# A change to a kernel

A Trainium2 kernel in raw Bass. Each change is traced through the code before it is run; then its result is given, and at the end why.

## The inputs

From the reference program:

~~~python
D_MODEL = 1024
BATCH = 1
SEQ = 512
DEPTH = 1
HEAD_DIM = 64
NSA_HEADS = 8
NSA_KV_GROUPS = 2
NSA_GROUP_SIZE = NSA_HEADS // NSA_KV_GROUPS
CMP_BLOCK = 32
CMP_STRIDE = 16
CMP_HIDDEN = 128
SEL_BLOCK = 64
SEL_TOP_N = 16
WINDOW = 512
Q_BLOCK = 128
FORCE_BONUS = 1.0e4
ROPE_THETA = 500000.0
ROPE_DIM = HEAD_DIM // 4
SGU_GROUPS = 4
SGU_CHUNK = 128
SGU_WIDTH = 512
SGU_GROUP_DIM = SGU_WIDTH // SGU_GROUPS
FFN_HIDDEN = -(-(8 * D_MODEL) // (3 * 256)) * 256
Q_WIDTH = NSA_HEADS * HEAD_DIM
KV_WIDTH = NSA_KV_GROUPS * HEAD_DIM
NSA_GATE_WIDTH = 3 * NSA_HEADS
MERGE_GATE_WIDTH = 2 * D_MODEL
IN_PROJ_WIDTH = Q_WIDTH + 6 * KV_WIDTH + NSA_GATE_WIDTH + 2 * SGU_WIDTH + MERGE_GATE_WIDTH
DEEPNORM_ALPHA = (2.0 * DEPTH) ** 0.25
DEEPNORM_BETA = (8.0 * DEPTH) ** -0.25
LN_EPS = 1e-5
NEG_INF = -1e30
kernel_name = "nsa_gmlp_hybrid_deepnorm"
~~~

The reference program's inputs, by name, type and shape:

~~~text
x: float32 [1, 512, 1024]
positions: int32 [1, 512]
w_in: float32 [1, 1024, 4376]
pe_ck: float32 [1, 32, 64]
w_ck1: float32 [1, 2048, 128]
w_ck2: float32 [1, 128, 64]
pe_cv: float32 [1, 32, 64]
w_cv1: float32 [1, 2048, 128]
w_cv2: float32 [1, 128, 64]
ln_sgu_g: float32 [1, 512]
ln_sgu_b: float32 [1, 512]
w_spatial: float32 [1, 4, 128, 128]
b_spatial: float32 [1, 4, 128]
w_branch_nsa: float32 [1, 512, 1024]
w_branch_sgu: float32 [1, 512, 1024]
w_out: float32 [1, 1024, 1024]
ln1_g: float32 [1, 1024]
ln1_b: float32 [1, 1024]
w_ffn_gate: float32 [1, 1024, 2816]
w_ffn_up: float32 [1, 1024, 2816]
w_ffn_down: float32 [1, 2816, 1024]
ln2_g: float32 [1, 1024]
ln2_b: float32 [1, 1024]
~~~

## The kernel

This version passes the check below. Parts that the changes do not touch are left out, as marked.

~~~python
def build_layer(nc, T):
    import math
    from contextlib import ExitStack
    import numpy as np
    import concourse.bass as bass
    from concourse import mybir
    fp32 = mybir.dt.float32
    f32r = mybir.dt.float32r
    i32 = mybir.dt.int32
    ALU = mybir.AluOpType
    ACT = mybir.ActivationFunctionType
    AX = mybir.AxisListType
    ds = bass.ds
    P = 128
    SEQ, D = T["x"].shape[1:]
    MT = SEQ // P
    KD = D // P
    DH = 64
    G, R = 2, 4
    PAIRS = R
    NCB = 31
    NB = 32
    STRIDE, BLOCK = 16, 32
    SG = 512
    F = T["w_ffn_gate"].shape[2]
    FT = F // P
# ... lines 27 to 29 left out
    ALPHA = 2.0 ** 0.25
# ... lines 31 to 40 left out
    N_MERGE = 2 * D // 256
    U_BRANCH = U_FILL0 + N_MERGE - 2
    U_OUT = U_BRANCH + 4
    U_FFN = U_OUT + 4
# ... lines 45 to 51 stand in the diff
    FILL_FIRST = 2
    x_d = T["x"][0].rearrange("(m p) c -> p m c", p=P)
    out_d = T["out"][0].rearrange("(m p) c -> p m c", p=P)
    w_in_d = T["w_in"][0].rearrange("(k p) n -> p k n", p=P)
    ck1_d = T["w_ck1"][0].rearrange("(j p) h -> p j h", p=P)
    cv1_d = T["w_cv1"][0].rearrange("(j p) h -> p j h", p=P)
    nsa_d = T["w_branch_nsa"][0].rearrange("(g k d) n -> g d k n", g=G, k=PAIRS)
    sgu_d = T["w_branch_sgu"][0].rearrange("(k p) n -> p k n", p=P)
    wout_d = T["w_out"][0].rearrange("(k p) n -> p k n", p=P)
    gate_d = T["w_ffn_gate"][0].rearrange("(k p) n -> p k n", p=P)
    up_d = T["w_ffn_up"][0].rearrange("(k p) n -> p k n", p=P)
    down_d = T["w_ffn_down"][0].rearrange("(f p) n -> p f n", p=P)
    def as_rows(v):
        return v.rearrange("n -> () n").broadcast_to([P, v.shape[0]])
# ... lines 66 to 71 left out
    with ExitStack() as ctx:
        def sb(name, shape, dt, scope=ctx):
            return scope.enter_context(nc.sbuf_tensor(name, shape, dt))
        def sem(name):
            return ctx.enter_context(nc.semaphore(name))
        stage0 = sb("stage0", [P, 2048], fp32)
        lent = ExitStack()
        stage1 = sb("stage1", [P, 2048], fp32, lent)
        lent.close()
        vs = sb("vs", [P, 2048], f32r)
        stage = (stage0, stage1)
        wh = sb("wh", [P, 2, 2048], f32r)
        wl = sb("wl", [P, 2, 2048], f32r)
        xh = sb("xh", [P, KD, SEQ], f32r)
        xl = sb("xl", [P, KD, SEQ], f32r)
        ath = sb("ath", [P, 4096], f32r)
        atl = sb("atl", [P, 4096], f32r)
# ... lines 89 to 134 left out
        vmv = sb("vmv", [P, MT, 2], fp32, first)
        vrs = sb("vrs", [P, 4, MT], fp32, first)
        first.close()
# ... lines 138 to 145 stand in the diff
        mix = sb("mix", [P, 4, 512], fp32, second)
        scrap = sb("scrap", [P, 1], fp32, second)
        part_sum = sb("part_sum", [P, 2, 256], fp32, second)
        early = ExitStack()
        sb("fact_before", [P, FT - 16, SEQ], fp32, early)
# ... lines 151 to 155 left out
        fact = sb("fact", [P, FT, SEQ], fp32, second)
# ... lines 157 to 197 left out
        sgh = att(ath, 0, 2048).rearrange("p (k s) -> p k s", k=4)
        sgl = att(atl, 0, 2048).rearrange("p (k s) -> p k s", k=4)
        hth = ath[:, :].rearrange("p (k s) -> p k s", k=KD)
        htl = atl[:, :].rearrange("p (k s) -> p k s", k=KD)
        late_h, late_l = ath[:, 0:2048], atl[:, 0:2048]
        def raw_quads(b, ks, f):
            return stage[b][:, :].rearrange("p (k n) -> p k n", k=8)[:, ks, P * f:P * f + P]
        K0, K1, K01 = slice(0, 4), slice(4, 8), slice(0, 8)
# ... lines 206 to 213 stand in the diff
            return t[:, 2 * q:2 * q + 2, :].rearrange("p a b -> p (a b)").rearrange("p (k c) -> p k c", c=256)
        def t_raw_quad(q):
            return t_quad(fact, 1 + q // 2) if q % 2 else t_quad(mix, q // 2)
        ah = xh[:, :, :].rearrange("p (r f) s -> p r f s", f=2)
        al = xl[:, :, :].rearrange("p (r f) s -> p r f s", f=2)
        ps = ctx.enter_context(nc.psum_tensor("ps", [P, 8, 512], fp32))
        PT0, O0, M0 = 2, 4, 6
        def ring(t, slot):
            return t[slot][:, :] if t is stage else t[:, slot, :]
        def w4(t, slot, n=512):
# ... lines 224 to 226 left out
        def w2d(t, slot):
            return ring(t, slot).rearrange("p (f n) -> p f n", f=2)
# ... lines 229 to 237 left out
        def late_count(u, slot):
            return 16 * (u - slot) + LATE[slot]
        w_arrived = [sem("w_arrived0"), sem("w_arrived1")]
        w_hi, w_lo, w_used = sem("w_hi"), sem("w_lo"), sem("w_used")
# ... lines 242 to 280 left out
        x2_arrived, ln_arrived = sem("x2_arrived"), sem("ln_arrived")
# ... lines 282 to 284 left out
        ffn_half, silu_ok, fact_ok = sem("ffn_half"), sem("silu_ok"), sem("fact_ok")
        t_raw, t_hi, t_lo = sem("t_raw"), sem("t_hi"), sem("t_lo")
# ... lines 287 to 293 stand in the diff
        stored = sem("stored")
        block = ctx.enter_context(nc.Block())
        STEPS = [(qt, g, pr, br) for qt in TILE_ORDER for g in range(G) for pr in range(2) for br in range(3)]
        N_STEPS = len(STEPS)
        SOFT_STEPS = [a for a in range(N_STEPS) if STEPS[a][3] < 2]
        SOFT = {a: s for s, a in enumerate(SOFT_STEPS)}
# ... lines 300 to 310 left out
        for v in range(N_FILL - 1):
            end = next(i for i in range(N_STEPS + 3) if fills_done(i + 1) >= 2 * v + 2)
# ... lines 313 to 325 left out
        def _(sp):
            def load(u, slot, parts, lo=None):
                sp.wait_ge(w_lo, u - 1 if lo is None else lo)
                for dst, src in parts:
                    sp.dma_start(dst, src).then_inc(w_arrived[slot], 16)
# ... lines 331 to 366 left out
            def nsa_rows(col):
                s = w4(stage, 0)
                return [(s[DH * g:DH * g + DH, :, :], nsa_d[g][:, :, ds(col, 512)]) for g in range(G)]
            load(U_BRANCH, 0, nsa_rows(0), U_BRANCH)
            sp.wait_ge(pv_done, N_STEPS)
            load(U_BRANCH + 1, 1, rows4(sgu_d, 1, 0, 0, 512))
            load(U_BRANCH + 2, 0, nsa_rows(512))
            load(U_BRANCH + 3, 1, rows4(sgu_d, 1, 0, 512, 512))
            sp.wait_ge(o_end, PAIRS)
            sp.dma_start(y[:, :, :], x_d).then_inc(x2_arrived, 16)
            with sp.Fori(0, 2) as c:
                for kh in range(2):
# ... lines 379 to 397 stand in the diff
                sp.dma_start(out_d[:, m, :], y[:, m, :]).then_inc(stored, 16)
            m = MT - 1
            for half in range(2):
                c = slice(512 * half, 512 * half + 512)
                sp.wait_ge(h_ok[half], MT + m + 1)
                sp.dma_start(out_d[:, m, c], y[:, m, c]).then_inc(stored, 16)
            sp.wait_ge(stored, 16 * (MT + 1))
        @block.gpsimd
        def _(pool):
# ... lines 407 to 471 left out
            for c, tok in ((0, tok_k), (1, tok_v)):
                step(pool.memset(flat[:, c, :, :, NCB:NB], 0.0))
                pool.wait_ge(tok, 4)
                for g in range(G):
                    src = tok2[:, c, g, :].rearrange("p (n j) -> p j n", j=8)
# ... lines 477 to 481 left out
                src = flat[:, c].rearrange("p j g n -> p (j g n)")
# ... lines 483 to 488 left out
            for br, v in ((0, kva[:, :, 3 * P:4 * P]), (1, kvb[:, :, P:2 * P])):
                for g in range(G):
                    src = v[:, :, DH * g:DH * g + DH]
                    hi = v_t[:, br, :, g, g, :]
# ... lines 493 to 508 left out
            def mix_first(n, b, again=True):
                pool.wait_ge(w_arrived[b], late_count(n + U_SEVEN, b))
                if again:
                    pool.wait_ge(quad_lo, 3 * n - 1)
                pool.tensor_tensor(quads(mix, 0), raw_quads(b, K0, 1), raw_quads(b, K1, 1),
                                   ALU.add).then_inc(mix_s1, 1)
            def mix_third(n, b):
                pool.wait_ge(mix_s4, n + 1)
                pool.tensor_tensor(quads(mix, 3), raw_quads(b, K0, 0), raw_quads(b, K0, 1),
                                   ALU.subtract).then_inc(mix_s3, 1)
            pool.wait_ge(second_neg, 1)
            pool.dma_start(second_l[:, :], stage[1][:, :], accum_op=ALU.add).then_inc(second_in, 16)
            pool.wait_ge(second_in, 16)
            pool.wait_ge(w_hi, U_FFN + 2)
            pool.wait_ge(w_lo, U_FFN + 1)
            pool.memset(scrap[:, :], 0.0).then_inc(w_lo, 1)
# ... lines 525 to 527 left out
            mix_first(1, 1)
            mix_third(1, 1)
            with pool.Fori(1, N_SEVEN // 2) as j:
# ... lines 531 to 536 stand in the diff
                came, count = arrived(u)
                act.wait_ge(w_arrived[came], count)
                act.wait_ge(w_used, u - 1)
                act.copy(wh[:, slot, 0:n], stage[came][:, 0:n]).then_inc(w_hi, 1)
            def late_split(u, slot):
                act.wait_ge(w_arrived[slot], 16 * (u - slot) + LATE[slot])
                act.wait_ge(w_used, u - 1)
                act.copy(wh[:, slot, :], stage[slot][:, :]).then_inc(w_hi, 1)
            def hi(dst, src):
                return act.copy(dst, src)
            for k in range(KD):
                act.wait_ge(xt_done, k + 1)
                hi(xh[:, k, :], ps[:, 4 + k % 4, :]).then_inc(xt_hi, 1)
                act.wait_ge(q_arrived[k], 16)
                hi(w4(wh, k // 4)[:, k % 4, :], w4(stage, k // 4)[:, k % 4, :]).then_inc(
                    quarter_hi if k % 4 < 3 else w_hi, 1)
            def take_rows(c, dst, n, m):
                act.wait_ge(rows_done, 3 * c + m + 1)
                act.copy(dst[:, m, :], ps[:, m, 0:n]).then_inc(raw_act, 1)
# ... lines 556 to 581 left out
            def operand_hi(t):
                act.wait_ge(tr_done, t + 1)
                bank = ps[:, 4 + t % 4, :]
                if t < 4:
                    for shifted in range(2):
                        for g in range(G):
                            of, to = rows_of(g), rows_of(g ^ shifted)
# ... lines 589 to 621 left out
            def hidden_hi(c):
                act.wait_ge(hid_tr, c + 1)
                src = ps[:, 2 + c, 256:256 + G * NB]
# ... lines 625 to 725 left out
            def split_to(dst, u, slot, used):
                act.wait_ge(w_arrived[slot], arrived(u)[1])
                act.wait_ge(w_used, used)
                act.copy(dst, stage[slot][:, :]).then_inc(w_hi, 1)
# ... lines 730 to 785 left out
            def silu_sums(n, f):
                act.wait_ge(sum_ok, 2 * n + f + 1)
                act.activation(hid_sg[:, f, :], hid_sg[:, f, :], ACT.Silu).then_inc(silu_ok, 1)
            def seven(n, b, begin=False, end=False):
                if not begin:
                    act.wait_ge(prod_read, 4 * n - 2)
                prod_out(n)
                if not end:
                    act.wait_ge(prod_done, 5 * n + 2)
                    raw_hi(n + 1, 1 - b)
                if not end:
                    act.wait_ge(prod_done, 5 * n + 3)
                    mix_hi(n + 1, 0)
                if b == 0:
                    silu_sums(n, 0)
                if not end:
                    act.wait_ge(prod_done, 5 * n + 5)
                    mix_hi(n + 1, 1)
                    last_hi(n + 1, 1 - b)
                if b == 0:
                    silu_sums(n, 1)
            act.wait_ge(w_used, U_SEVEN - 1)
            raw_hi(0, 0)
            mix_hi(0, 0)
# ... lines 810 to 847 stand in the diff
        def _(dve):
            step = Steps(dve, dve_step)
            def split(u, slot, n=2048):
                dve.wait_ge(w_hi, u + 1)
                dve.tensor_tensor(wl[:, slot, 0:n], stage[slot][:, 0:n], wh[:, slot, 0:n].bitcast(fp32),
                                  ALU.subtract).then_inc(w_lo, 1)
            def fill_split(u):
                dve.wait_ge(w_hi, u + 1)
                dve.tensor_tensor(wl[:, u % 2, :], stage[0][:, :], wh[:, u % 2, :].bitcast(fp32),
                                  ALU.subtract).then_inc(w_lo, 1)
            def lo(dst, src, h):
                return dve.tensor_tensor(dst, src, h.bitcast(fp32), ALU.subtract)
            for k in range(KD):
                dve.wait_ge(xt_hi, k + 1)
                lo(xl[:, k, :], ps[:, 4 + k % 4, :], xh[:, k, :]).then_inc(xt_lo, 1)
                if k % 4 < 3:
                    dve.wait_ge(quarter_hi, 3 * (k // 4) + k % 4 + 1)
                else:
                    dve.wait_ge(w_hi, k // 4 + 1)
                lo(w4(wl, k // 4)[:, k % 4, :], w4(stage, k // 4)[:, k % 4, :], w4(wh, k // 4)[:, k % 4, :]).then_inc(
# ... lines 868 to 885 left out
            def operand_lo(t):
                bank = ps[:, 4 + t % 4, :]
                if t < 4:
                    dve.wait_ge(op_hi, 4 * (t - 1))
                    for shifted in range(2):
                        for g in range(G):
                            of, to = rows_of(g), rows_of(g ^ shifted)
# ... lines 893 to 932 left out
            def hidden_lo(c):
                dve.wait_ge(hid_hi, c + 1)
                src = ps[:, 2 + c, 256:256 + G * NB]
# ... lines 936 to 1018 left out
            def first_fill(part):
                u, cols = U_FILL0 + 1, slice(*((0, 512), (512, 1024), (1024, 2048))[part])
# ... lines 1021 to 1024 left out
            def lo_quarter(u, quarter):
# ... lines 1026 to 1029 left out
                part = slice(512 * quarter, 512 * quarter + 512)
# ... lines 1031 to 1097 left out
            def split_to(dst, src_h, u, slot):
                dve.wait_ge(w_hi, u + 1)
                lo(dst, stage[slot][:, :], src_h).then_inc(w_lo, 1)
            def moments(m, half):
                return dve.bn_stats(stat[:, m, half, :], y[:, m, 512 * half:512 * half + 512])
            def add_rows(m, half, bank):
                ym = y[:, m, 512 * half:512 * half + 512]
                return dve.scalar_tensor_tensor(out=ym, in0=ym, scalar=ALPHA, in1=ps[:, bank, :], op0=ALU.mult,
                                                op1=ALU.add)
            def variance(m, groups=None):
                groups = stat[:, m, :, :] if groups is None else groups
                step(dve.bn_aggr(mv[:, m, :], groups.rearrange("p a b -> p (a b)")))
                dve.tensor_scalar(nrm[:, m, 0:1], mv[:, m, 1:2], EPS, None, ALU.add).then_inc(var_ok, 1)
            def ht_lo_of(m):
                dve.wait_ge(ht_hi, m + 1)
                lo(htl[:, :, P * m:P * m + P],
                   ps[:, 4 + 2 * (m % 2):6 + 2 * (m % 2), :].rearrange("p b (k t) -> p (b k) t", k=4),
                   hth[:, :, P * m:P * m + P]).then_inc(ht_lo, 1)
            def norm(k):
                ln, m = divmod(k, MT)
                v, root, r, t = [nrm[:, m, c:c + 1] for c in range(4)]
# ... lines 1119 to 1125 stand in the diff
                dve.wait_ge(sq_ok, k + 1)
                step.later(dve.reciprocal(r, root))
                at = step.n
                centre(1)
                dve.wait_ge(dve_step, at)
                step.later(dve.scalar_tensor_tensor(out=t, in0=r, scalar=v, in1=r, op0=ALU.mult, op1=ALU.mult))
# ... lines 1132 to 1134 left out
                step.later(dve.tensor_scalar(t, t, -0.5, 1.5, ALU.mult, ALU.add))
                at = step.n
                centre(3)
                dve.wait_ge(dve_step, at)
# ... lines 1139 to 1145 stand in the diff
            for m in range(MT):
                if m < 3:
                    dve.wait_ge(rows_done, 15 + m + 1)
                else:
                    dve.wait_ge(w_used, U_OUT + 2)
                add_rows(m, 0, m).then_inc(mg_lo, 1)
                dve.wait_ge(mg_lo, KD + m + 1)
                moments(m, 0)
            split(U_OUT + 3, 1)
            split_to(first_l[:, :], first_h[:, :], U_FFN, 0)
            dve.wait_ge(ln_arrived, 64)
            for m in range(MT):
                if m < 3:
                    dve.wait_ge(rows_done, 18 + m + 1)
                else:
                    dve.wait_ge(w_used, U_FFN)
                add_rows(m, 1, m).then_inc(mg_lo, 1)
# ... lines 1163 to 1217 left out
            def tile_half(n, b, f, half):
                cols = slice(256 * half, 256 * half + 256)
# ... lines 1220 to 1251 left out
            def fact_of(n, f):
                dve.wait_ge(silu_ok, n + f + 4)
                dve.wait_ge(sum_ok, 2 * n + f + 1)
                gt = fact[:, ds(n + 3 + f, 1), :]
                dve.tensor_tensor(gt, hid_sg[:, f:f + 1, :], gt, ALU.mult).then_inc(fact_ok, 1)
            def seven(n, b, begin=False):
                sum_11(n, b)
                mix_second(n + 1, 1 - b)
                raw_lo(n + 1, 1 - b)
                mix_fourth(n + 1, 1 - b)
                sums_shared(n, b, begin)
                mix_lo(n + 1, 0)
                sum_12(n, b)
                if b:
                    fact_of(n, 0)
                sum_22(n, b)
                mix_lo(n + 1, 1)
                sum_21(n, b)
                last_lo(n + 1, 1 - b)
                if b:
                    fact_of(n, 1)
            mix_second(0, 0)
            mix_fourth(0, 0)
            raw_lo(0, 0)
            mix_lo(0, 0)
# ... lines 1277 to 1336 stand in the diff
                pe.matmul(out, stationary, mh, start=start, stop=False)
                return pe.matmul(out, stationary, ml, start=False, stop=stop)
            def transpose(out, in_, k=P):
# ... lines 1340 to 1354 left out
            for k in range(KD):
# ... lines 1356 to 1362 left out
                for m in range(MT):
                    tok = slice(P * m, P * m + P)
# ... lines 1365 to 1370 left out
            def tokens(u, lh, ll, n, before, after=None):
                for kh in range(2):
                    pe.wait_ge(w_lo, u + kh + 1)
                    before(kh, None)
                    for m in range(MT):
                        before(kh, m)
                        for k in range(4):
                            kk = 4 * kh + k
                            tok = slice(P * m, P * m + P)
# ... lines 1380 to 1400 left out
            def operand(t):
# ... lines 1402 to 1411 left out
                for m in range(MT):
                    src = (kva[:, m, P * t:P * t + P] if t < 3 else
# ... lines 1414 to 1431 left out
            def compress(c, u):
                pe.wait_ge(w_lo, u + 1)
                pe.wait_ge(flat_ok, c + 1)
                for j in range(16):
                    cols = slice(G * NB * j, G * NB * (j + 1))
# ... lines 1437 to 1594 left out
            def last_rows(m, kh):
                tok = slice(P * m, P * m + P)
# ... lines 1597 to 1627 left out
            for half in range(2):
                tok = slice(SEQ // 2 * half, SEQ // 2 * half + SEQ // 2)
# ... lines 1630 to 1651 left out
            def seven(n, begin=False):
                pe.wait_ge(quad_lo, 3 * n + 1)
                if not begin:
                    pe.wait_ge(prod_copy, n)
                product(0, 0, h_quad(hth, K0, 0), h_quad(htl, K0, 0)).then_inc(prod_done, 1)
                if not begin:
                    pe.wait_ge(prod_read, 4 * n - 3)
                product(1, 1, h_quad(hth, K1, 0), h_quad(htl, K1, 0)).then_inc(prod_done, 1)
                pe.wait_ge(quad_lo, 3 * n + 2)
                if not begin:
                    pe.wait_ge(prod_read, 4 * n - 1)
                product(2, 4, t_quad(xh, 0), t_quad(xl, 0))
                product(3, 5, t_quad(xh, 1), t_quad(xl, 1)).then_inc(prod_done, 1)
                pe.wait_ge(quad_lo, 3 * n + 3)
                if not begin:
                    pe.wait_ge(prod_read, 4 * n)
                product(4, 6, h_quad(hth, K1, 1), h_quad(htl, K1, 1)).then_inc(prod_done, 1)
                product(5, 7, t_quad(xh, 2), t_quad(xl, 2)).then_inc(prod_done, 1)
                pe.wait_ge(w_lo, n + U_SEVEN + 1)
                if begin:
                    pe.wait_ge(fact_ok, 4)
                else:
                    pe.wait_ge(sum_ok, 2 * n)
                product(6, 2, t_quad(xh, 3), t_quad(xl, 3)).then_inc(w_used, 1)
            pe.wait_ge(silu_ok, 4)
            pe.wait_ge(t_lo, 4)
# ... lines 1678 to 1734 stand in the diff
        "w_spatial", "b_spatial", "w_branch_nsa", "w_branch_sgu", "w_out", "ln1_g", "ln1_b", "w_ffn_gate",
        "w_ffn_up", "w_ffn_down", "ln2_g", "ln2_b"]
def kernel(**inputs):
# ... lines 1738 to 1751 left out
~~~

## The check

Each version is built for the chip and then run in the instruction-level simulator with its race detector on. The run must end, and the outputs must be finite and agree with the reference within bounds. A version can fail by a data race, a semaphore race, a deadlock, NaN or inf, wrong values, a read of memory that it has not written, or a refusal by the build. The simulator fills memory that was never written with NaN and refuses most reads of bytes that still belong to an earlier tile. The race detector takes semaphore waits and drains, with what follows from them, as order. Queue order serves between TensorE's matmuls and transposes, except in the row-tile case below; on another engine it does not order a compute instruction's write after an earlier compute instruction's read, whatever the distance. It also counts as data races, when nothing orders them, two engines on one PSUM bank and 32-partition quadrant, reads included; two matmuls from different row tiles of one tiling mode into one bank and quadrant; and two Pool instructions in which different Q7 cores both read or both write the same 16 partitions, the cores being counted from each operand's start partition. A wait on an engine's compute instruction covers its earlier compute instructions. Most reads of SBUF or PSUM bytes last written under another tensor's name are refused, padding included.

## Change 1, to the kernel above

~~~diff
--- before.py
+++ after.py
@@ -45,7 +45,8 @@
     U_DOWN = U_FFN + FT
     U_SEVEN = U_FFN + 4
     N_SEVEN = FT - 4
-    N_DOWN = FT // 2
+    N_PAIR = FT // 2 - 4
+    N_DOWN = 2 * N_PAIR + 4
     TILE_ORDER = (0, 1, 3, 2)
     FILL_SHARE = {0: 1.0, 1: 1.1, 2: 1.0, 3: 1.1, -1: 0.95}
     FILL_BRANCH = (2.75, 1.75, 2.2)
@@ -138,8 +139,7 @@
         second = ExitStack()
         hid_sg = sb("hid_sg", [P, 2, SEQ], fp32, second)
         y = sb("y", [P, MT, D], fp32, second)
-        lng = sb("lng", [P, 2, D], fp32, second)
-        lnb = sb("lnb", [P, 2, D], fp32, second)
+        ln_rows = sb("ln_rows", [P, 4, D], fp32, second)
         stat = sb("stat", [P, MT, 2, 6], fp32, second)
         mv = sb("mv", [P, MT, 2], fp32, second)
         nrm = sb("nrm", [P, MT, 5], fp32, second)
@@ -206,8 +206,30 @@
         def quads(t, q, count=1):
             flat_t = t[:, :, :].rearrange("p a b -> p (a b)")
             return flat_t[:, 512 * q:512 * (q + count)].rearrange("p (k c) -> p k c", c=P)
-        def spare_quad(t):
-            return t[:, 1, 1536:2048]
+        def down_stage(t):
+            return (stage0[:, :], stage1[:, :], mix[:, :, :].rearrange("p a b -> p (a b)"))[t % 3]
+        def down_count(t):
+            return 32 * (t // 3 + 1)
+        def pair_of(t):
+            return t if t < N_PAIR else t - N_PAIR
+        def down_width(t):
+            return 1536 if t < N_PAIR else 2048
+        def down_w(t_hl, t):
+            if t == N_DOWN - 2:
+                return late_h if t_hl is wh else late_l
+            return t_hl[:, t % 2, 0:down_width(t)]
+        def down_a(t_hl, t):
+            return t_hl[:, 2 * (t % 4):2 * (t % 4) + 2, :].rearrange("p a b -> p (a b)")
+        def fact_half(f, half):
+            return fact[:, f, 256 * half:256 * half + 256]
+        h1_raw = ln_rows[:, 0:2, :].rearrange("p a (b c) -> p (a b) c", c=256)
+        h1_h, h1_l = [t[:, 2048:4096].rearrange("p (j c) -> p j c", c=256) for t in (ath, atl)]
+        q1_kept = ln_rows[:, 0, :].rearrange("p (a n) -> p a n", a=2)
+        q2_kept = ln_rows[:, 1, :].rearrange("p (a n) -> p a n", a=2)
+        q3_kept = hid_sg[:, :, :]
+        both_kept = fact[:, 0:2, :]
+        BOTH_BANKS, FIVE_BANKS, SEVEN_BANKS, FOUR_BANKS = (0, 1), (3, 6), (2, 7), (4, 5)
+        ROW_BANKS = (BOTH_BANKS, FIVE_BANKS, SEVEN_BANKS, FOUR_BANKS)
         def h_quad(t, ks, half):
             return t[:, ks, 256 * half:256 * half + 256]
         def t_quad(t, q):
@@ -287,7 +309,12 @@
         mix_s1, mix_s2, mix_s3, mix_s4 = [sem(f"mix_s{k}") for k in range(1, 5)]
         quad_hi, quad_lo = sem("quad_hi"), sem("quad_lo")
         prod_done, prod_copy, prod_read, sum_ok = sem("prod_done"), sem("prod_copy"), sem("prod_read"), sem("sum_ok")
-        tile0_hi, tile0_lo, tile0_used = sem("tile0_hi"), sem("tile0_lo"), sem("tile0_used")
+        h1_ok, h1_hi, h1_lo = sem("h1_ok"), sem("h1_hi"), sem("h1_lo")
+        h2_ok, h4_ok, h4_hi, h4_lo = sem("h2_ok"), sem("h4_ok"), sem("h4_hi"), sem("h4_lo")
+        e1_in = [sem("e1_in0"), sem("e1_in1"), sem("e1_in2")]
+        e_ok, neg_ok, low_in = sem("e_ok"), sem("neg_ok"), sem("low_in")
+        d_arrived = [sem("d_arrived0"), sem("d_arrived1"), sem("d_arrived2")]
+        q_done, kept, evicted = sem("q_done"), sem("kept"), sem("evicted")
         a_hi, a_lo = sem("a_hi"), sem("a_lo")
         second_neg, second_in = sem("second_neg"), sem("second_in")
         rows_out = sem("rows_out")
@@ -379,19 +406,20 @@
                     load(2 * c + U_OUT + kh, kh, rows4(wout_d, kh, kh, 512 * c, 512))
             sp.wait_ge(mg_lo, KD)
             for i, (g_, b_) in enumerate((("ln1_g", "ln1_b"), ("ln2_g", "ln2_b"))):
-                sp.dma_start(lng[:, i, :], as_rows(T[g_][0])).then_inc(ln_arrived, 16)
-                sp.dma_start(lnb[:, i, :], as_rows(T[b_][0])).then_inc(ln_arrived, 16)
+                sp.dma_start(ln_rows[:, 2 * i, :], as_rows(T[g_][0])).then_inc(ln_arrived, 16)
+                sp.dma_start(ln_rows[:, 2 * i + 1, :], as_rows(T[b_][0])).then_inc(ln_arrived, 16)
             with sp.Fori(0, FT // 2) as i:
                 load(2 * i + U_FFN, 0, rows8(gate_d, 0, 256 * i))
                 load(2 * i + U_FFN + 1, 1, rows8(up_d, 1, 256 * i))
-            def down(j, slot):
-                s = w2d(stage, slot)
-                load(U_DOWN + j, slot, [(s[:, f:f + 1, :], down_d[:, ds(2 * j + f, 1), :]) for f in range(2)])
-            with sp.Fori(0, N_DOWN // 2) as i:
-                for b in range(2):
-                    down(2 * i + b, b)
-            if N_DOWN % 2:
-                down(N_DOWN - 1, (N_DOWN - 1) % 2)
+            for t in range(N_DOWN):
+                sp.wait_ge(w_lo, U_DOWN + (t - 2 if t >= 3 else min(t, 1) - 1))
+                st, j = down_stage(t), pair_of(t)
+                if t < N_PAIR:
+                    parts = [(st[:, 0:512], down_d[:, 2 * j, 0:512]), (st[:, 512:1536], down_d[:, 2 * j + 1, :])]
+                else:
+                    parts = [(st[:, 1024 * f:1024 * f + 1024], down_d[:, 2 * j + f, :]) for f in range(2)]
+                for dst, src in parts:
+                    sp.dma_start(dst, src).then_inc(d_arrived[t % 3], 16)
             for m in range(MT - 1):
                 for h in h_ok:
                     sp.wait_ge(h, MT + m + 1)
@@ -531,6 +559,17 @@
                 for b in range(2):
                     mix_first(2 * j + b, b)
                     mix_third(2 * j + b, b)
+            for t in range(N_PAIR, 2 * N_PAIR):
+                st = down_stage(t)
+                pool.wait_ge(d_arrived[t % 3], down_count(t))
+                pool.dma_start(st[:, 0:512], st[:, 512:1024], accum_op=ALU.add).then_inc(e1_in[t % 3], 16)
+            for i, t in enumerate(range(N_DOWN - 3, N_DOWN)):
+                pool.wait_ge(neg_ok, i + 1)
+                pool.dma_start(down_w(wl, t), down_stage(t), accum_op=ALU.add).then_inc(low_in, 16)
+                pool.wait_ge(low_in, 16 * (i + 1))
+                pool.wait_ge(w_hi, U_DOWN + t + 1)
+                pool.wait_ge(w_lo, U_DOWN + t)
+                pool.memset(scrap[:, :], 0.0).then_inc(w_lo, 1)
         @block.scalar
         def _(act):
             def split(u, slot, n=2048):
@@ -810,38 +849,85 @@
             act.wait_ge(w_used, U_SEVEN)
             mix_hi(0, 1)
             last_hi(0, 0)
-            hi(spare_quad(wh), fact[:, 0, :]).then_inc(tile0_hi, 1)
             seven(0, 0, begin=True)
             seven(1, 1)
             with act.Fori(1, N_SEVEN // 2 - 1) as j:
                 for b in range(2):
                     seven(2 * j + b, b)
             seven(N_SEVEN - 2, 0)
-            def tiles_hi(j, slot):
-                act.copy(ah[:, slot, :, :], fact[:, ds(2 * j, 2), :]).then_inc(a_hi, 1)
             n = N_SEVEN - 1
-            act.wait_ge(w_arrived[0], late_count(U_DOWN, 0))
+            def a_hi_of(t):
+                j, to = pair_of(t), down_a(xh, t)
+                if t < N_PAIR:
+                    hi(to[:, 0:512].rearrange("p (f n) -> p f n", f=2),
+                       fact[:, 2 * j:2 * j + 2, 0:256]).then_inc(a_hi, 1)
+                elif t < 2 * N_PAIR:
+                    act.wait_ge(h4_ok, j + 1)
+                    hi(to[:, 0:512], fact[:, 2 * j, :])
+                    hi(to[:, 512:768], fact_half(2 * j + 1, 1)).then_inc(a_hi, 1)
+                else:
+                    act.wait_ge(fact_ok, 2 * j + 2)
+                    hi(to.rearrange("p (f n) -> p f n", f=2), fact[:, 2 * j:2 * j + 2, :]).then_inc(a_hi, 1)
+            def h4_hi_of(t):
+                act.wait_ge(h4_ok, t + 1)
+                hi(down_a(xh, t)[:, 512:768], fact_half(2 * t + 1, 0)).then_inc(h4_hi, 1)
+            def h1_hi_of(j):
+                act.wait_ge(h1_ok, 2 * j + 2)
+                hi(h1_h[:, j, :], h1_raw[:, j, :]).then_inc(h1_hi, 1)
+            def w_hi_of(t):
+                act.wait_ge(w_used, U_DOWN + t - 1)
+                if N_PAIR <= t < 2 * N_PAIR:
+                    act.wait_ge(e_ok, 3 * (t - N_PAIR + 1))
+                act.wait_ge(d_arrived[t % 3], down_count(t))
+                hi(down_w(wh, t), down_stage(t)[:, 0:down_width(t)]).then_inc(w_hi, 1)
+            def w_both_of(t):
+                if t != N_DOWN - 2:
+                    act.wait_ge(w_used, U_DOWN + t - 1)
+                act.wait_ge(d_arrived[t % 3], down_count(t))
+                act.mul(down_w(wl, t), down_stage(t), -1.0).then_inc(neg_ok, 1)
+                hi(down_w(wh, t), down_stage(t)).then_inc(w_hi, 1)
+            def keep(to, banks):
+                for i, bank in enumerate(banks):
+                    last = act.copy(to[:, i, :], ps[:, bank, :])
+                last.then_inc(kept, 1)
             act.wait_ge(prod_read, 4 * n - 2)
             prod_out(n)
+            act.wait_ge(d_arrived[0], down_count(0))
             act.wait_ge(prod_done, 5 * n + 2)
-            hi(wh[:, 0, 0:1024], stage[0][:, 0:1024]).then_inc(quad_hi, 1)
+            hi(wh[:, 0, 0:1024], stage0[:, 0:1024]).then_inc(quad_hi, 1)
             act.wait_ge(prod_done, 5 * n + 3)
-            hi(wh[:, 0, 1024:2048], stage[0][:, 1024:2048]).then_inc(w_hi, 1)
-            hi(ah[:, 0, 1, :], fact[:, 1, :]).then_inc(a_hi, 1)
-            act.wait_ge(tile0_used, 1)
-            late_split(U_DOWN + 1, 1)
-            act.wait_ge(fact_ok, FT)
-            tiles_hi(1, 1)
-            with act.Fori(0, (N_DOWN - 5) // 2) as i:
-                for b in range(2):
-                    late_split(2 * i + U_DOWN + b + 2, b)
-                    tiles_hi(2 * i + b + 2, b)
-            late_split(U_DOWN + N_DOWN - 3, 0)
-            tiles_hi(N_DOWN - 3, 0)
-            split_to(late_h, U_DOWN + N_DOWN - 2, 1, U_DOWN)
-            tiles_hi(N_DOWN - 2, 2)
-            tiles_hi(N_DOWN - 1, 3)
-            split_to(wh[:, 1, :], U_DOWN + N_DOWN - 1, 0, U_DOWN + N_DOWN - 3)
+            hi(wh[:, 0, 1024:1536], stage0[:, 1024:1536]).then_inc(w_hi, 1)
+            act.wait_ge(h1_ok, 4)
+            a_hi_of(0)
+            a_hi_of(1)
+            h4_hi_of(0)
+            act.wait_ge(w_used, U_DOWN)
+            for p in range(2 * N_PAIR):
+                if p == N_PAIR:
+                    act.wait_ge(w_used, U_DOWN + N_PAIR)
+                    act.wait_ge(fact_ok, FT)
+                    keep(q3_kept, FIVE_BANKS)
+                w_hi_of(p + 1)
+                if p == N_PAIR - 1:
+                    act.wait_ge(q_done, 1)
+                    keep(q1_kept, BOTH_BANKS)
+                elif p == N_PAIR:
+                    act.wait_ge(q_done, 2)
+                    act.wait_ge(h1_lo, N_PAIR)
+                    keep(q2_kept, FOUR_BANKS)
+                elif p == 2 * N_PAIR - 1:
+                    act.wait_ge(q_done, 3)
+                    keep(both_kept, BOTH_BANKS)
+                if p + 1 < N_PAIR:
+                    h4_hi_of(p + 1)
+                a_hi_of(p + 2)
+                if p < N_PAIR:
+                    h1_hi_of(p)
+            w_both_of(N_DOWN - 3)
+            a_hi_of(N_DOWN - 2)
+            w_both_of(N_DOWN - 2)
+            a_hi_of(N_DOWN - 1)
+            w_both_of(N_DOWN - 1)
             for m in range(MT):
                 root(MT + m)
         @block.vector
@@ -1119,7 +1205,7 @@
                 def centre(quarter):
                     c = slice(256 * quarter, 256 * quarter + 256)
                     step.later(dve.scalar_tensor_tensor(out=y[:, m, c], in0=y[:, m, c], scalar=mv[:, m, 0:1],
-                                                        in1=lng[:, ln, c], op0=ALU.subtract, op1=ALU.mult))
+                                                        in1=ln_rows[:, 2 * ln, c], op0=ALU.subtract, op1=ALU.mult))
                 centre(0)
                 if k == 2:
                     ht_lo_of(1)
@@ -1139,7 +1225,7 @@
                 step(dve.tensor_tensor(t, t, r, ALU.mult))
                 for half in range(2):
                     c = slice(512 * half, 512 * half + 512)
-                    dve.scalar_tensor_tensor(out=y[:, m, c], in0=y[:, m, c], scalar=t, in1=lnb[:, ln, c],
+                    dve.scalar_tensor_tensor(out=y[:, m, c], in0=y[:, m, c], scalar=t, in1=ln_rows[:, 2 * ln + 1, c],
                                              op0=ALU.mult, op1=ALU.add).then_inc(h_ok[half], 1)
             dve.wait_ge(x2_arrived, 16)
             split(U_OUT + 2, 0)
@@ -1277,60 +1363,157 @@
             rows_of_fact(1)
             mix_lo(0, 1)
             last_lo(0, 0)
-            dve.wait_ge(tile0_hi, 1)
-            lo(spare_quad(wl), fact[:, 0, :], spare_quad(wh)).then_inc(tile0_lo, 1)
+            def first_sums(j):
+                dve.wait_ge(fact_ok, 2 * j + 2)
+                a11, a21, a22 = [fact[:, ds(2 * j + f, 1), 256 * half:256 * half + 256]
+                                 for f, half in ((0, 0), (0, 1), (1, 1))]
+                dve.tensor_tensor(h1_raw[:, ds(j, 1), :], a21, a22, ALU.subtract).then_inc(h1_ok, 1)
+                dve.wait_ge(h1_ok, 2 * j + 1)
+                dve.tensor_tensor(a21, a11, a21, ALU.subtract).then_inc(h1_ok, 1)
             seven(0, 0, True)
+            first_sums(0)
             seven(1, 1)
-            with dve.Fori(1, N_SEVEN // 2 - 1) as j:
+            first_sums(1)
+            with dve.Fori(1, N_PAIR - 1) as j:
+                for b in range(2):
+                    seven(2 * j + b, b)
+                first_sums(j + 1)
+            with dve.Fori(N_PAIR - 1, N_SEVEN // 2 - 1) as j:
                 for b in range(2):
                     seven(2 * j + b, b)
             seven(N_SEVEN - 2, 0)
-            def tiles_lo(j, slot):
-                dve.wait_ge(a_hi, j + 1)
-                dve.tensor_tensor(al[:, slot, :, :], fact[:, ds(2 * j, 2), :], ah[:, slot, :, :].bitcast(fp32),
-                                  ALU.subtract).then_inc(a_lo, 1)
-            def first_down(part):
-                if part:
-                    dve.wait_ge(w_hi, U_DOWN + 1)
+            def a_lo_of(t):
+                j, to, high = pair_of(t), down_a(xl, t), down_a(xh, t)
+                dve.wait_ge(a_hi, t + 1)
+                if t < N_PAIR:
+                    lo(to[:, 0:512].rearrange("p (f n) -> p f n", f=2), fact[:, 2 * j:2 * j + 2, 0:256],
+                       high[:, 0:512].rearrange("p (f n) -> p f n", f=2)).then_inc(a_lo, 1)
+                elif t < 2 * N_PAIR:
+                    lo(to[:, 0:512], fact[:, 2 * j, :], high[:, 0:512])
+                    lo(to[:, 512:768], fact_half(2 * j + 1, 1), high[:, 512:768]).then_inc(a_lo, 1)
                 else:
-                    dve.wait_ge(quad_hi, 3 * N_SEVEN + 1)
-                cols = slice(1024 * part, 1024 * part + 1024)
-                return lo(wl[:, 0, cols], stage[0][:, cols], wh[:, 0, cols])
+                    lo(to.rearrange("p (f n) -> p f n", f=2), fact[:, 2 * j:2 * j + 2, :],
+                       high.rearrange("p (f n) -> p f n", f=2)).then_inc(a_lo, 1)
+            def second_sum(j):
+                dve.wait_ge(a_lo, j + 1)
+                a11 = fact_half(2 * j, 0)
+                dve.tensor_tensor(a11, h1_raw[:, j, :], a11, ALU.subtract).then_inc(h2_ok, 1)
+            def fourth_sum(j):
+                dve.wait_ge(h2_ok, j + 1)
+                a12 = fact_half(2 * j + 1, 0)
+                dve.tensor_tensor(a12, a12, fact_half(2 * j, 0), ALU.add).then_inc(h4_ok, 1)
+            def h1_lo_of(j):
+                dve.wait_ge(h1_hi, j + 1)
+                lo(h1_l[:, j, :], h1_raw[:, j, :], h1_h[:, j, :]).then_inc(h1_lo, 1)
+            def h4_lo_of(t):
+                dve.wait_ge(h4_hi, t + 1)
+                lo(down_a(xl, t)[:, 512:768], fact_half(2 * t + 1, 0), down_a(xh, t)[:, 512:768]).then_inc(h4_lo, 1)
+            def w_lo_of(t):
+                dve.wait_ge(w_hi, U_DOWN + t + 1)
+                lo(down_w(wl, t), down_stage(t)[:, 0:down_width(t)], down_w(wh, t)).then_inc(w_lo, 1)
+            def quarter(t, q):
+                return down_stage(t)[:, 512 * q:512 * q + 512]
+            def third_and_second(t):
+                dve.wait_ge(e1_in[t % 3], 16 * ((t - N_PAIR) // 3 + 1))
+                dve.tensor_tensor(quarter(t, 1), quarter(t, 1), quarter(t, 3), ALU.add).then_inc(e_ok, 1)
+                dve.wait_ge(e_ok, 3 * (t - N_PAIR) + 1)
+                dve.tensor_tensor(quarter(t, 3), quarter(t, 0), quarter(t, 3), ALU.add).then_inc(e_ok, 1)
+            def fourth(t):
+                dve.wait_ge(e_ok, 3 * (t - N_PAIR) + 2)
+                dve.tensor_tensor(quarter(t, 2), quarter(t, 2), quarter(t, 3), ALU.add).then_inc(e_ok, 1)
             n = N_SEVEN - 1
             sum_11(n, 1)
-            first_down(0).then_inc(quad_lo, 1)
+            dve.wait_ge(quad_hi, 3 * N_SEVEN + 1)
+            lo(wl[:, 0, 0:1024], stage0[:, 0:1024], wh[:, 0, 0:1024]).then_inc(quad_lo, 1)
             sums_shared(n, 1)
+            dve.wait_ge(w_hi, U_DOWN + 1)
+            lo(wl[:, 0, 1024:1536], stage0[:, 1024:1536], wh[:, 0, 1024:1536]).then_inc(w_lo, 1)
+            a_lo_of(0)
+            second_sum(0)
             sum_12(n, 1)
+            fourth_sum(0)
             sum_22(n, 1)
+            h4_lo_of(0)
             sum_21(n, 1)
-            first_down(1).then_inc(w_lo, 1)
-            dve.wait_ge(a_hi, 1)
-            lo(al[:, 0, 1, :], fact[:, 1, :], ah[:, 0, 1, :]).then_inc(a_lo, 1)
-            fact_of(n, 0)
-            fact_of(n, 1)
-            split(U_DOWN + 1, 1)
-            tiles_lo(1, 1)
-            with dve.Fori(0, (N_DOWN - 5) // 2) as i:
-                for b in range(2):
-                    split(2 * i + U_DOWN + b + 2, b)
-                    tiles_lo(2 * i + b + 2, b)
-            split(U_DOWN + N_DOWN - 3, 0)
-            tiles_lo(N_DOWN - 3, 0)
-            split_to(late_l, late_h, U_DOWN + N_DOWN - 2, 1)
-            tiles_lo(N_DOWN - 2, 2)
-            tiles_lo(N_DOWN - 1, 3)
-            split_to(wl[:, 1, :], wh[:, 1, :], U_DOWN + N_DOWN - 1, 0)
+            for p in range(2 * N_PAIR):
+                t = p + 1
+                a_lo_of(t)
+                if t < N_PAIR:
+                    if p:
+                        h1_lo_of(p - 1)
+                    second_sum(t)
+                    fourth_sum(t)
+                else:
+                    if p - 1 < N_PAIR:
+                        h1_lo_of(p - 1)
+                betas = N_PAIR <= t + 1 < 2 * N_PAIR
+                if betas and t >= N_PAIR:
+                    third_and_second(t + 1)
+                w_lo_of(t)
+                if t < N_PAIR:
+                    h4_lo_of(t)
+                if betas:
+                    if t < N_PAIR:
+                        third_and_second(t + 1)
+                    fourth(t + 1)
+                if p == 0:
+                    fact_of(n, 0)
+                    fact_of(n, 1)
+            def evict(m, half, bank, op, start=False):
+                ym = y[:, m, 512 * half:512 * half + 512]
+                if start:
+                    dve.scalar_tensor_tensor(out=ym, in0=ym, scalar=ALPHA, in1=bank, op0=ALU.mult,
+                                             op1=op).then_inc(evicted, 1)
+                else:
+                    dve.tensor_tensor(ym, ym, bank, op).then_inc(evicted, 1)
+            a_lo_of(N_DOWN - 3)
+            dve.wait_ge(q_done, 4)
+            for i in range(2):
+                evict(i, 1, ps[:, FIVE_BANKS[i], :], ALU.add, True)
+                evict(2 + i, 1, ps[:, FIVE_BANKS[i], :], ALU.add, True)
+            dve.wait_ge(q_done, 5)
+            for i in range(2):
+                evict(2 + i, 0, ps[:, SEVEN_BANKS[i], :], ALU.add, True)
+            dve.wait_ge(evicted, 4)
+            for i in range(2):
+                evict(2 + i, 1, ps[:, SEVEN_BANKS[i], :], ALU.subtract)
+            dve.wait_ge(w_used, U_DOWN + 2 * N_PAIR)
+            dve.wait_ge(evicted, 6)
+            for i in range(2):
+                evict(2 + i, 0, ps[:, FOUR_BANKS[i], :], ALU.add)
+            dve.wait_ge(kept, 4)
+            for i in range(2):
+                evict(i, 0, q1_kept[:, i, :], ALU.add, True)
+            for i in range(2):
+                evict(i, 1, both_kept[:, i, :], ALU.subtract)
+            dve.wait_ge(evicted, 12)
+            for i in range(2):
+                evict(i, 0, q2_kept[:, i, :], ALU.add)
+            a_lo_of(N_DOWN - 2)
+            for i in range(2):
+                evict(2 + i, 1, both_kept[:, i, :], ALU.subtract)
+            for i in range(2):
+                evict(2 + i, 0, both_kept[:, i, :], ALU.add)
+            dve.wait_ge(evicted, 18)
+            for i in range(2):
+                evict(2 + i, 1, q3_kept[:, i, :], ALU.subtract)
+            a_lo_of(N_DOWN - 1)
+            def add_last(m, half):
+                ym = y[:, m, 512 * half:512 * half + 512]
+                return dve.tensor_tensor(ym, ym, ps[:, ROW_BANKS[m][half], :], ALU.add)
+            dve.wait_ge(evicted, 22)
             for m in range(MT):
                 for half in range(2):
                     dve.wait_ge(rows_out, 2 * m + half + 1)
-                    step(add_rows(m, half, 2 * m + half))
+                    step(add_last(m, half))
                     step(moments(m, half))
                 variance(m)
                 norm(MT + m)
         @block.tensor
         def _(pe):
-            def one_pass(i, out, sh, sl, mh, ml, start, stop):
-                return pe.matmul(out, (sh, sh, sl)[i], (mh, ml, mh)[i], start=start and i == 0, stop=stop and i == 2)
+            def one_pass(i, out, sh, sl, mh, ml, start, stop, again=False):
+                return pe.matmul(out, (sh, sh, sl)[i], (mh, ml, mh)[i], start=start and i == 0, stop=stop and i == 2,
+                                 skip_group_check=again)
             def mm3(*product):
                 return [one_pass(i, *product) for i in range(3)][-1]
             def mm2(out, stationary, mh, ml, start, stop):
@@ -1678,57 +1861,90 @@
             seven(0, True)
             with pe.Fori(1, N_SEVEN) as n:
                 seven(n)
-            def down(m, half, f, ring, dh, dl, start, stop):
-                tok = slice(P * m, P * m + P)
-                c = slice(512 * half, 512 * half + 512)
-                return mm3(ps[:, 2 * m + half, :], ah[:, ring, f, tok], al[:, ring, f, tok], dh[:, f, c], dl[:, f, c],
-                           start, stop)
-            def down_unit(j, slot):
-                pe.wait_ge(w_lo, U_DOWN + 1 + j)
-                pe.wait_ge(a_lo, j + 1)
-                for m in range(MT):
-                    for f in range(2):
-                        for half in range(2):
-                            last = down(m, half, f, slot, w2d(wh, slot), w2d(wl, slot), False, False)
-                last.then_inc(w_used, 1)
-            pe.wait_ge(quad_lo, 3 * N_SEVEN + 1)
-            pe.wait_ge(tile0_lo, 1)
-            for m in (2, 0, 3, 1):
-                if m == 2:
-                    pe.wait_ge(prod_read, 4 * N_SEVEN - 1)
-                elif m == 3:
+            def product_rows(banks, ah_, al_, q, t, start, stop, again=False):
+                c = slice(512 * q, 512 * q + 512)
+                for i, bank in enumerate(banks):
+                    tok = slice(P * i, P * i + P)
+                    last = mm3(ps[:, bank, :], ah_[:, tok], al_[:, tok], down_w(wh, t)[:, c], down_w(wl, t)[:, c],
+                               start, stop, again)
+                return last
+            def operand_of(t, part):
+                return [down_a(t_hl, t)[:, 256 * part:256 * part + 256] for t_hl in (xh, xl)]
+            n = N_SEVEN - 1
+            for t in range(N_PAIR):
+                begin, end = t == 0, t == N_PAIR - 1
+                if begin:
+                    pe.wait_ge(quad_lo, 3 * N_SEVEN + 1)
+                    pe.wait_ge(prod_copy, N_SEVEN)
+                    pe.wait_ge(prod_read, 4 * n + 1)
+                else:
+                    pe.wait_ge(w_lo, U_DOWN + t + 1)
+                pe.wait_ge(a_lo, t + 1)
+                last = product_rows(BOTH_BANKS, *operand_of(t, 0), 0, t, begin, end)
+                if end:
+                    last.then_inc(q_done, 1)
+                if begin:
+                    pe.wait_ge(prod_read, 4 * n + 3)
+                    pe.wait_ge(w_lo, U_DOWN + 1)
+                last = product_rows(FOUR_BANKS, *operand_of(t, 1), 1, t, begin, end)
+                if end:
+                    last.then_inc(q_done, 1)
+                if begin:
+                    pe.wait_ge(sum_ok, 2 * n + 1)
+                pe.wait_ge(h4_lo, t + 1)
+                product_rows(FIVE_BANKS, *operand_of(t, 2), 2, t, begin, end).then_inc(w_used, 1)
+            for j in range(N_PAIR):
+                t = N_PAIR + j
+                begin, end = j == 0, j == N_PAIR - 1
+                pe.wait_ge(w_lo, U_DOWN + t + 1)
+                pe.wait_ge(a_lo, t + 1)
+                if begin:
+                    pe.wait_ge(kept, 1)
+                last = product_rows(BOTH_BANKS, *operand_of(t, 0), 3, t, False, end, True)
+                if end:
+                    last.then_inc(q_done, 1)
+                pe.wait_ge(h1_lo, j + 1)
+                if begin:
+                    pe.wait_ge(kept, 2)
+                last = product_rows(FIVE_BANKS, h1_h[:, j, :], h1_l[:, j, :], 0, t, False, end, True)
+                if end:
+                    last.then_inc(q_done, 1)
+                if begin:
                     pe.wait_ge(prod_read, 4 * N_SEVEN)
-                elif m == 1:
                     pe.wait_ge(sum_ok, 2 * N_SEVEN)
-                tok = slice(P * m, P * m + P)
-                for half in range(2):
-                    c = slice(512 * half, 512 * half + 512)
-                    last = mm3(ps[:, 2 * m + half, :], spare_quad(wh)[:, tok], spare_quad(wl)[:, tok],
-                               w2d(wh, 0)[:, 0, c], w2d(wl, 0)[:, 0, c], True, False)
-            last.then_inc(tile0_used, 1)
-            pe.wait_ge(w_lo, U_DOWN + 1)
-            pe.wait_ge(a_lo, 1)
+                last = product_rows(SEVEN_BANKS, *operand_of(t, 1), 1, t, begin, end)
+                if end:
+                    last.then_inc(q_done, 1)
+                if begin:
+                    pe.wait_ge(kept, 3)
+                product_rows(FOUR_BANKS, *operand_of(t, 2), 2, t, begin, end).then_inc(w_used, 1)
+            def down(t, m, half, f, start, stop):
+                tok = slice(512 * f + P * m, 512 * f + P * m + P)
+                c = slice(1024 * f + 512 * half, 1024 * f + 512 * half + 512)
+                return mm3(ps[:, ROW_BANKS[m][half], :], down_a(xh, t)[:, tok], down_a(xl, t)[:, tok],
+                           down_w(wh, t)[:, c], down_w(wl, t)[:, c], start, stop)
+            t = 2 * N_PAIR
+            pe.wait_ge(w_lo, U_DOWN + t + 1)
+            pe.wait_ge(a_lo, t + 1)
             for m in range(MT):
-                for half in range(2):
-                    last = down(m, half, 1, 0, w2d(wh, 0), w2d(wl, 0), False, False)
+                if m == 0:
+                    pe.wait_ge(kept, 4)
+                else:
+                    pe.wait_ge(evicted, (4, 8, 10)[m - 1])
+                for f in range(2):
+                    for half in range(2):
+                        last = down(t, m, half, f, f == 0, False)
             last.then_inc(w_used, 1)
-            down_unit(1, 1)
-            with pe.Fori(1, (N_DOWN - 3) // 2) as i:
-                for b in range(2):
-                    down_unit(2 * i + b, b)
-            late = ((0, w2d(wh, 0), w2d(wl, 0)),
-                    (2, late_h.rearrange("p (f n) -> p f n", f=2), late_l.rearrange("p (f n) -> p f n", f=2)),
-                    (3, w2d(wh, 1), w2d(wl, 1)))
             for m in range(MT):
                 order = ([(half, j) for half in range(2) for j in range(3)] if m else
                          [(half, j) for j in range(3) for half in range(2)])
                 for half, j in order:
-                    ring, dh, dl = late[j]
+                    t = N_DOWN - 3 + j
                     if m == 0 and half == 0:
-                        pe.wait_ge(w_lo, U_DOWN + N_DOWN - 2 + j)
-                        pe.wait_ge(a_lo, N_DOWN - 2 + j)
+                        pe.wait_ge(w_lo, U_DOWN + t + 1)
+                        pe.wait_ge(a_lo, t + 1)
                     for f in range(2):
-                        last = down(m, half, f, ring, dh, dl, False, j == 2 and f == 1)
+                        last = down(t, m, half, f, False, j == 2 and f == 1)
                     if j == 2:
                         last.then_inc(rows_out, 1)
 _INS = ["x", "positions", "w_in", "pe_ck", "w_ck1", "w_ck2", "pe_cv", "w_cv1", "w_cv2", "ln_sgu_g", "ln_sgu_b",
~~~

### Trace

1. Hunks in order.
   - Constants: `N_PAIR = FT // 2 - 4`, `N_DOWN = 2 * N_PAIR + 4`.
   - `lng`/`lnb` merge into `ln_rows`.
   - Helpers: three stages (`stage0`, `stage1`, `mix`), `down_w` slots in `wh`/`wl`, a four-slot `down_a` ring in `xh`/`xl`, kept areas in `ln_rows`, `hid_sg` and `fact`, and new bank pairs.
   - New semaphores.
   - SP: loads of the down weights counted on `d_arrived`.
   - Pool: accumulating DMAs for sums and for the last three low parts.
   - Scalar: splits, `keep`, `w_both_of`.
   - Vector: gain and bias taken from `ln_rows`, Winograd sums, low parts, `evict`.
   - Tensor: seven products per pair, then plain tiles t=14..17.

2. Numbers. FFN_HIDDEN is 11·256 = 2816, so FT=22, N_SEVEN=18, N_PAIR=7, N_DOWN=18. `U_SEVEN + N_SEVEN` = U_FFN+22 = U_DOWN. Units t=0..6 and 7..13 are the two passes over pairs 0..6; t=14..17 are pairs 7..10. `ln_rows` has the size of `lng` plus `lnb`, so space does not grow there.

3. Is the algebra right? The A sums are h1=A21-A22, S3=A11-A21, h2=h1-A11, h4=A12+h2. The weight sums are q0=B11+B12, q1=B12+B22, q3=B11+B12+B22, q2=B21+q3. With Q1=A11B11, Q2=A12B21, Q3=h4·B22, Q4=A22·q2, Q5=h1·q0, Q6=h2·q3, Q7=S3·q1:
   - C12 = Q3+Q5-(Q1+Q6), which expands to A11B12+A12B22.
   - C21 = Q7+Q4+Q1+Q6, which expands to A21B11+A22B21.
   - C22 = Q5-Q7-Q1-Q6, which expands to A21B12+A22B22.

   The `evict` calls form these sums, with ALPHA applied once for each of the eight (m, half). Values close.

4. Loads. The wait is `U_DOWN + (t - 2 if t >= 3 ...)`. For t=3, w_lo ≥ U_DOWN+1 means unit 0 has been split out of `stage0`. t=2 goes to `mix` at w_lo ≥ U_DOWN, which `last_lo(17)` gives after `mix_lo(17, 1)`. For t=16, `down_count` is 32·6, and units 1, 4, 7, 10, 13, 16 give six pairs of 16. The loads close.

5. Can the Pool sum race with a split? `e1_in` for t=7,8,9 goes to slots 1,2,0, and t=10 waits for 32. The chain of `e_ok` counts 3(t-7)+1, +2, +3 orders the three Vector sums, and `w_hi_of` waits for `3 * (t - N_PAIR + 1)`. Closed.

6. Can `q1_kept` overwrite an h1_raw row still being read? At p=6 Scalar has waited in `w_hi_of(7)` for e_ok ≥ 3. Vector gives that in `fourth(7)` at its p=5, after `h1_lo_of(4)`. Rows 0..3 are therefore finished. `q2_kept` waits for `h1_lo` ≥ 7. `hid_sg` is kept after `fact_ok` ≥ 22. All close.

7. PSUM reuse at the start of the products. Banks 0,1 wait for prod_copy 18 and prod_read 69, and banks 4,5 wait for 71, matching `4 * n - 3` and `4 * n - 1` of `seven` at n=18. Banks 3,6 wait for sum_ok 35 and for `h4_lo`, which Vector gives after `sum_22`. Which sum reads bank 6 stands in left-out lines; by the structure product 4 belongs to C12, i.e. `sum_12`. The Trainium skill's PSUM page makes any two engines on one bank and quadrant a collision. Later reuse is guarded by `kept` 1, 2, 3, 4 and by `evicted` 4, 8, 10, which match the order of the evictions (FIVE 1-4, SEVEN 5-8, FOUR 9-10). No fault shows.

8. The operand ring. `a_hi_of(p + 2)` writes slot (p+2)%4, last used by unit p-2, and `w_hi_of(p + 1)` has just waited for w_used ≥ U_DOWN+p, so units to p-1 are done. `a_hi_of(0)` and `a_hi_of(1)` overwrite t_quads 0 and 1 after prod_done 5n+3, which follows products 2 and 3. Closed.

9. The weight ring at the end. `down_w` gives `t_hl[:, t % 2, ...]` except for t=16, which goes to `late_h`/`late_l`. So t=14 is in slot 0, t=15 in slot 1, t=16 in `ath`/`atl`, and t=17 in slot 1 again. When is slot 1 free for t=17?
   - `w_both_of(t)` runs `act.wait_ge(w_used, U_DOWN + t - 1)` whenever `t != N_DOWN - 2`. For t=15 this is U_DOWN+14; for t=17 it is U_DOWN+16.

10. Count of `w_used`. The eighteen `seven` calls add one each at `product(6, 2, ...)`, and Scalar takes `act.wait_ge(w_used, U_DOWN)` as all of them done. The first pass adds 7 on FIVE_BANKS. The second adds 7 on FOUR_BANKS, and Vector's `dve.wait_ge(w_used, U_DOWN + 2 * N_PAIR)` agrees with U_DOWN+14. The block for t=14 ends with `last.then_inc(w_used, 1)`: U_DOWN+15. The final loop over m and j increments only `rows_out`. The highest value is therefore U_DOWN+15.

11. Could the base be one higher? The removed code bounds it: its last wait was `U_DOWN + N_DOWN - 3` with N_DOWN=11, i.e. U_DOWN+8. Its units 0, 1 and 2..7 made eight increments, which just meets that wait from base U_DOWN. A higher base would also let the wait for the last product of pass two open before that product had ended. The base is U_DOWN.

12. What follows from the wait for U_DOWN+16? Scalar stops before `act.mul(down_w(wl, 17), ...)`. `neg_ok` stays at 2, so Pool stops at `pool.wait_ge(neg_ok, 3)` and `w_lo` stays at U_DOWN+17. Tensor at m=0, half 0, j=2 waits for `w_lo` ≥ U_DOWN+18 and never gets it. No `rows_out` comes, Vector stops at `dve.wait_ge(rows_out, 1)`, and SP never stores.

13. Could an increment by t=15 have helped? The final loop reads t=15 from slot 1 for m=0..3, interleaved with t=17, while m=0's j=2 needs t=17. Slot 1 cannot hold both, so the wait asks for a release that cannot come before the need. Had the wait been lower, the write would have raced with the reads of t=15. The slot choice `t % 2` is the root: the removed code put its last unit in a slot already released.

14. Remaining places. `low_in` runs one DMA at a time, and Pool's `w_lo` increments follow Vector's through `pool.wait_ge(w_lo, U_DOWN + t)`. Vector's dependent evictions have waits at 4, 6, 12, 18 and 22. The casting, accumulating DMA into `wl` is issued from GpSimd, where the Trainium skill's DMA page puts both casts and accumulation.

15. Weighing. The unmet wait in `w_both_of(17)` holds on every schedule and lies on the only path to the output. The bank 6 release in step 7 is the one open point ahead of it, and it looks consistent. The forecast is that the run stops with Scalar waiting for w_used U_DOWN+16, one above its largest value.

Verdict before the run: it deadlocks (chance of passing: 3 in 100).

### Result

The version deadlocked.

~~~text
DeadlockException: Deadlock detected!
simulate(): machine quiescent with 7 timeline(s) still parked — deadlock:
  The program has branches, so an instruction said to be still to come may never run.
  Core 0: ACT is stuck at I-1633 (EventSemaphore, just before kernel.py:887): w_used (Sem104) is 65 and must be >= 66. Everything found on this core that adds to it has run; PE I-6805 (Matmult, kernel.py:1515) is the last in program order.
  Core 0: PL is stuck at I-600 (DMACopy, kernel.py:568): neg_ok (Sem240) is 2 and must be >= 3. ACT I-1634 (Activation, kernel.py:887) would add 1, but comes 1 instruction after I-1633, where ACT is stuck.
  Core 0: DVE is stuck at I-3496 (TensorTensor, kernel.py:1503): rows_out (Sem252) is 0 and must be >= 1. PE I-6841 (Matmult, kernel.py:1515) would add 1, but comes 6 instructions after I-6835, where PE is stuck; 7 more instructions would add to it.
  Core 0: PE is stuck at I-6835 (EventSemaphore, just before kernel.py:1515): w_lo (Sem103) is 67 and must be >= 68. PL I-604 (Memset, kernel.py:572) would add 1, but comes 2 instructions after I-600, where PL is stuck.
  Core 0: SP is stuck at I-269 (EventSemaphore, just before kernel.py:426): h_ok0 (Sem208) is 4 and must be >= 5. DVE I-3521 (TensorScalarPtr, kernel.py:1228) would add 1, but comes 15 instructions after I-3496, where DVE is stuck; 3 more instructions would add to it.
~~~

## Trying a fix

Steps 9 to 13 found this: ACT's w_used is 65 and must be >= 66, U_DOWN+15 against U_DOWN+16, in `w_both_of(17)`. The repair must give t=17 a released slot: slot 0, freed by t=14 at U_DOWN+15; lowering the wait alone would overwrite t=15.

~~~diff
--- before.py
+++ after.py
@@ -218,5 +218,5 @@
             if t == N_DOWN - 2:
                 return late_h if t_hl is wh else late_l
-            return t_hl[:, t % 2, 0:down_width(t)]
+            return t_hl[:, 0 if t == N_DOWN - 1 else t % 2, 0:down_width(t)]
         def down_a(t_hl, t):
             return t_hl[:, 2 * (t % 4):2 * (t % 4) + 2, :].rearrange("p a b -> p (a b)")
@@ -883,5 +883,5 @@
             def w_both_of(t):
                 if t != N_DOWN - 2:
-                    act.wait_ge(w_used, U_DOWN + t - 1)
+                    act.wait_ge(w_used, U_DOWN + min(t - 1, N_DOWN - 3))
                 act.wait_ge(d_arrived[t % 3], down_count(t))
                 act.mul(down_w(wl, t), down_stage(t), -1.0).then_inc(neg_ok, 1)
~~~

Unit 15 still waits for U_DOWN+14, while unit 17 waits for U_DOWN+15, after which no reader of slot 0 remains. Scalar, Pool and Tensor all take the slot from `down_w`, so they agree, and no space is added. The new risk is what the deadlock hid: the last row sums, the second normalisation, the values and possible races. The traced counts and the algebra support those, so a pass is likely. Chance of passing: 87 in 100.

The patched version passed the check.

The run confirms that t=17 can be split into slot 0 once t=14 has released it, and that values and order past the old stop hold; the patched version was not run on a chip. The patch cures the fault and gives up no part of the change. Both hunks ran together, so neither is proven alone. By the code, though, the old wait kept with slot 0 would still ask for U_DOWN+16.

## Why change 1 failed

The rule is that a wait can be met only by increments that the program makes and whose own waits do not depend on it, and that a ring slot has to be released before its next contents are needed. Both follow from the code.

Before the change the last unit, 10, went to slot 1, whose previous user was unit 7. The units kept for the final loop were in three different places, so none waited for another's release.

A chip would hang too: the rule is the code's own arithmetic, and the Trainium skill's page on debugging hangs names an unsatisfiable semaphore wait as a cause.

The trace in hindsight. Steps 9, 10 and 12 decided it and hold. The printed counts also bear out the base that step 11 took. Step 13 rightly said that a lower wait alone would race, and the repair changes the slot as well.

Step 4's release by `last_lo` and step 7's claim that `sum_12` reads bank 6 rested on left-out lines. The patched version keeps both unchanged, so the simulator does not object; nothing is shown for the chip. The run showed no second fault.

To carry over. When a new tail loop reuses a ring of slots, count every increment of the release semaphore against the largest wait. Check also that the slot's last reader can finish before the new contents are needed.
